# A change to a kernel

A Trainium2 kernel in Tile. Each change is traced through the code before it is run; then its result is given, and at the end why.

## The inputs

From the reference program:

~~~python
D_MODEL = 1024
BATCH = 1
SEQ = 512
DEPTH = 1
EPS = 1e-6
CONV_WIDTH = D_MODEL
CONV_K = 3
GDN_HEADS = 8
GDN_DK = 128
GDN_DV = 128
GDN_CONV_K = 4
GDN_CHUNK = 64
GDN_QK = GDN_HEADS * GDN_DK
GDN_VW = GDN_HEADS * GDN_DV
D_FF = 256 * ((8 * D_MODEL // 3 + 255) // 256)
FFN_CONV_K = 3
IN_SPLITS = (CONV_WIDTH, CONV_WIDTH, CONV_WIDTH, GDN_QK, GDN_QK, GDN_VW, GDN_VW, GDN_HEADS, GDN_HEADS, D_MODEL, D_MODEL)
IN_WIDTH = sum(IN_SPLITS)
kernel_name = "hybrid_shortconv_gdn_gated_merge_convffn"
_drawn_inputs = setup_inputs
def setup_inputs(seed: int = 0) -> dict:
    key = jax.random.key(seed)
    ks = jax.random.split(key, 16)
    f32 = jnp.float32
    nrm = lambda k, shape, scale: jax.random.normal(k, shape, f32) * scale
    x = jax.random.normal(ks[0], (BATCH, SEQ, D_MODEL), f32)
    norm_mix_g = 1.0 + nrm(ks[1], (DEPTH, D_MODEL), 0.02)
    w_in = nrm(ks[2], (DEPTH, D_MODEL, IN_WIDTH), D_MODEL ** -0.5)
    conv_a_w = nrm(ks[3], (DEPTH, CONV_K, CONV_WIDTH), CONV_K ** -0.5)
    gdn_conv_w = nrm(ks[4], (DEPTH, GDN_CONV_K, 2 * GDN_QK + GDN_VW), GDN_CONV_K ** -0.5)
    gdn_A_log = jnp.log(jax.random.uniform(ks[5], (DEPTH, GDN_HEADS), f32, 1.0, 16.0))
    dt = jnp.exp(jax.random.uniform(ks[6], (DEPTH, GDN_HEADS), f32, np.log(1e-3), np.log(1e-1)))
    gdn_dt_bias = dt + jnp.log(-jnp.expm1(-dt))
    gdn_norm_g = 1.0 + nrm(ks[7], (DEPTH, GDN_DV), 0.02)
    w_a_out = nrm(ks[8], (DEPTH, CONV_WIDTH, D_MODEL), CONV_WIDTH ** -0.5)
    w_b_out = nrm(ks[9], (DEPTH, GDN_VW, D_MODEL), GDN_VW ** -0.5)
    w_o = nrm(ks[10], (DEPTH, D_MODEL, D_MODEL), D_MODEL ** -0.5)
    norm_ffn_g = 1.0 + nrm(ks[11], (DEPTH, D_MODEL), 0.02)
    w_up = nrm(ks[12], (DEPTH, D_MODEL, 2 * D_FF), D_MODEL ** -0.5)
    ffn_conv_w = nrm(ks[13], (DEPTH, FFN_CONV_K, 2 * D_FF), FFN_CONV_K ** -0.5)
    w_down = nrm(ks[14], (DEPTH, D_FF, D_MODEL), D_FF ** -0.5)
    norm_final_g = 1.0 + nrm(ks[15], (D_MODEL,), 0.02)
    return {"x": x, "norm_mix_g": norm_mix_g, "w_in": w_in, "conv_a_w": conv_a_w,
            "gdn_conv_w": gdn_conv_w, "gdn_A_log": gdn_A_log, "gdn_dt_bias": gdn_dt_bias,
            "gdn_norm_g": gdn_norm_g, "w_a_out": w_a_out, "w_b_out": w_b_out, "w_o": w_o,
            "norm_ffn_g": norm_ffn_g, "w_up": w_up, "ffn_conv_w": ffn_conv_w, "w_down": w_down,
            "norm_final_g": norm_final_g}
def setup_inputs(seed=0):
    import zlib
    import numpy as np
    out = dict(_drawn_inputs(seed))
    spreads = {}
    factors = {'gdn_norm_g': 8.0, 'norm_ffn_g': 4.185, 'norm_final_g': 2.856}
    for name, (base, spread) in spreads.items():
        noise = np.random.default_rng([zlib.crc32(name.encode()), seed]).standard_normal(out[name].shape)
        drawn = base * np.exp(spread * noise) if base else spread * noise
        out[name] = __import__('jax').numpy.asarray(drawn.astype(out[name].dtype))
    for name, factor in factors.items():
        out[name] = (out[name] * factor).astype(out[name].dtype)
    return out
~~~

## The kernel

This version passes the check below. Parts that the changes do not touch are left out, as marked.

~~~python
from collections import deque
from contextlib import ExitStack
import concourse.bass as bass
import concourse.tile as tile
from concourse import mybir
from concourse.masks import make_identity
from concourse._compat import with_exitstack
F32 = mybir.dt.float32
F32R = mybir.dt.float32r
AF = mybir.ActivationFunctionType
ALU = mybir.AluOpType
PSUM = bass.MemoryType.PSUM
DRAM = bass.MemoryType.DRAM
P = 128
S = 512
NT = S // P
D = 1024
ND = D // P
H = 8
DFF = 2816
NF = DFF // P
NA = NF - ND
EPS = 1e-6
C_BG, C_CG, C_XV, C_Q, C_K, C_V, C_Z, C_GA, C_GB = range(0, 36, 4)
GW = 256
Y_V, Y_T, Y_G, Y_N, Y_E, SLAB = 4, 17, 16, 3, 4, 4
Y_F = (5,4,4,2)
WARM = 3
WQ = 11
class Task:
    def __init__(self, gen):
        self.gen, self.done, self.mark = gen, False, 0
    def step(self):
        if not self.done:
            got = next(self.gen, self)
            if got is self:
                self.done = True
            elif got is not None:
                self.mark = got
    def until(self, mark):
        while not self.done and self.mark < mark:
            self.step()
    def finish(self):
        while not self.done:
            self.step()
@with_exitstack
def layer_kernel(ctx, tc, x, norm_mix_g, w_in, w_ab, conv_a_w, gdn_conv_w, gdn_A_log, gdn_dt_bias,
                 gdn_norm_g, w_a_out, w_b_out, w_o, norm_ffn_g, w_up, ffn_conv_w, w_down,
                 norm_final_g, out):
    nc = tc.nc
    pe, act, dve, pool = nc.tensor, nc.scalar, nc.vector, nc.gpsimd
    x2 = x[0]
    out2 = out[0]
    ps = ctx.enter_context(tc.tile_pool(name="ps", bufs=8, space=PSUM))
    dram = ctx.enter_context(tc.tile_pool(name="dram", bufs=1, space=DRAM))
    const = ctx.enter_context(tc.tile_pool(name="const", bufs=1))
    wp = ctx.enter_context(tc.tile_pool(name="wp", bufs=2))
    cnt = [0]
    def nm(s):
        cnt[0] += 1
        return f"{s}{cnt[0]}"
    def bank():
        return ps.tile([P, 512], F32, tag="ps", name=nm("ps"))
    chains, mids, backs, evacs, splits, sums_of = (deque() for _ in range(6))
    nmm = [0]
    def advance(queue, n):
        while n and queue:
            queue[0].step()
            if queue[0].done:
                queue.popleft()
            else:
                n -= 1
    def tick():
        advance(backs, 1)
        advance(mids, 1)
        advance(chains, 1)
        advance(evacs, 2)
        advance(splits, 1)
        advance(sums_of, 1)
    def drain(queue):
        while queue:
            advance(queue, 1)
    def mm(o, a, b, start, stop, free=False):
        pe.matmul(o, lhsT=a, rhs=b, start=start, stop=stop, skip_group_check=free)
        nmm[0] += o.shape[-1]
        if nmm[0] >= SLAB * S:
            nmm[0] -= SLAB * S
            tick()
    KO = (0, 2, 4, 6, 1, 3, 5, 7)
    def mm3(o, pairs, first=True, free=False):
        n = len(pairs)
        for i, (ah, al, bh, bl) in enumerate(pairs):
            mm(o, ah, bl, first and i == 0, False, free)
            mm(o, al, bh, False, False, free)
        for i, (ah, al, bh, bl) in enumerate(pairs):
            mm(o, ah, bh, False, i == n - 1, free)
    class Block:
        def __init__(self, src, quarter=(4, P)):
            self.src, self.quarter = src, quarter
            self.raw, self.ready = None, False
            self.wh, self.wl = {}, {}
        def load(self):
            if self.raw is not None:
                return
            self.raw = wp.tile([P, 4, *self.quarter], F32, tag="raw", bufs=2, name=nm("raw"))
            nc.sync.dma_start(out=self.raw, in_=self.src())
        def part(self, name, src):
            wh = self.wh[name] = wp.tile([P, *self.quarter], F32R, tag="wh", bufs=WQ, name=nm("wh"))
            wl = self.wl[name] = wp.tile([P, *self.quarter], F32R, tag="wl", bufs=WQ, name=nm("wl"))
            act.copy(out=wh, in_=src)
            dve.tensor_tensor(out=wl, in0=src, in1=wh.bitcast(F32), op=ALU.subtract)
        def split(self):
            if self.ready:
                return
            self.ready = True
            for q in range(4):
                self.part(q, self.raw[:, q])
                yield
    class SumBlock(Block):
        def split(self):
# ... lines 121 to 124 left out
            def to(q, a, b, op):
                dve.tensor_tensor(out=r[q], in0=a, in1=b, op=op)
# ... lines 127 to 144 left out
            yield
    def run_jobs(jobs):
        jobs[1][0].load()
        for i, (block, use) in enumerate(jobs):
            Task(block.split()).finish()
            drain(splits)
            if i + 1 < len(jobs):
                splits.append(Task(jobs[i + 1][0].split()))
            if i + 2 < len(jobs):
                jobs[i + 2][0].load()
            use(block.wh, block.wl)
    def piece(w, j, k):
        hk = k // (ND // 2)
        return w[(0, 1)[hk] if j == 0 else (3, 2)[hk]][:, k % (ND // 2)]
    def products(o, wh, wl, j, x_, lo=0, hi=S, order=KO):
        mm3(o[:, lo:hi], [(piece(wh, j, k), piece(wl, j, k), x_[0][:, k, lo:hi], x_[1][:, k, lo:hi])
                          for k in order])
    def col_job(w, i, xs, consume, pre=None):
        def use(wh, wl):
            if pre:
                pre()
            x_ = xs() if callable(xs) else xs
            for j in range(GW // P):
                o = bank()
                products(o, wh, wl, j, x_)
                evacs.append(Task(consume(j, o)))
        return Block(lambda: w[i]), use
# ... lines 172 to 178 left out
        def to(i, dst, a, c):
            dve.tensor_tensor(out=dst, in0=a, in1=c, op=ALU.subtract)
            yield
            act.copy(out=ts[0][:, i], in_=dst)
            dve.tensor_tensor(out=ts[1][:, i], in0=dst, in1=ts[0][:, i].bitcast(F32), op=ALU.subtract)
            yield
            yield
# ... lines 186 to 189 left out
    def sum_job(w, i, xs, sums, consume, place, pre=None):
        def use(wh, wl):
            if pre:
                pre()
            drain(sums_of)
            x_, ts = xs() if callable(xs) else xs, sums()
            A, B, C = bank(), bank(), bank()
            L, R = slice(0, HS), slice(HS, S)
            dst = place()
            u, v = scratch("u"), scratch("v")
            def times(o, form, b, first):
                mm3(o, [(wh[form][:, k], wl[form][:, k], b[0][:, k], b[1][:, k]) for k in range(ND // 2)],
                    first, not first)
            def quarter(K, T):
                return [x_[e][:, K * 4:K * 4 + 4, T * HS:T * HS + HS] for e in range(2)]
            def t(i_):
                return [ts[e][:, i_] for e in range(2)]
            def s12():
                act.copy(out=u[:, L], in_=A[:, L])
                dve.tensor_tensor(out=u[:, R], in0=A[:, R], in1=u[:, L], op=ALU.add)
                yield
            def s43():
                dve.tensor_tensor(out=v.rearrange("p (t c) -> p t c", t=2),
                                  in0=B.rearrange("p (t c) -> p t c", t=2),
                                  in1=u[:, R].unsqueeze(1).broadcast_to([P, 2, HS]), op=ALU.add)
                yield
            def outs():
                dve.tensor_tensor(out=dst[:, HS:HS + S], in0=C, in1=v, op=ALU.add)
                yield
                dve.tensor_tensor(out=dst[:, HS + S:], in0=B[:, L], in1=v[:, R], op=ALU.add)
                yield
            def last():
                act.copy(out=dst[:, L], in_=A[:, L])
                yield
                for j in range(2):
                    yield from consume(j, dst[:, j * S:(j + 1) * S])
# ... lines 226 to 240 left out
    def split(dst, idx, src):
        act.copy(out=dst[0][:, idx], in_=src)
        dve.tensor_tensor(out=dst[1][:, idx], in0=src, in1=dst[0][:, idx].bitcast(F32), op=ALU.subtract)
    def conv(dst, src, wcol, taps):
        act.activation(out=dst, in_=src, func=AF.Copy, scale=wcol(taps - 1))
        for j in range(taps - 2, -1, -1):
            sh = taps - 1 - j
            dve.scalar_tensor_tensor(out=dst[:, sh:], in0=src[:, :S - sh], scalar=wcol(j),
                                     in1=dst[:, sh:], op0=ALU.mult, op1=ALU.add)
            yield
    ident = const.tile([P, P], F32, name="ident")
    make_identity(nc, ident)
    nhalf = const.tile([P, 8], F32, name="nhalf")
    pool.memset(nhalf, -0.5)
    phalf = const.tile([P, 8], F32, name="phalf")
    pool.memset(phalf, 0.5)
    wA = const.tile([P, P], F32, name="wA")
    wF = const.tile([P, 133], F32, name="wF")
    room = {}
    def scratch(tag):
        return room["pool"].tile([P, S], F32, tag=tag, bufs=2, name=nm(tag))
    def pair_out():
        return room["pool"].tile([P, 2 * S], F32, tag="o", bufs=room.get("o", 3), name=nm("o"))
    p1 = ExitStack()
    hp = p1.enter_context(tc.tile_pool(name="hp", bufs=1))
    hT = [hp.tile([P, ND, S], F32R, tag=f"h{i}", name=f"hT{i}") for i in range(2)]
    yb = hp.tile([P, ND, S], F32, name="yb")
    p2 = ExitStack()
    gs = p2.enter_context(tc.tile_pool(name="gs", bufs=1))
    small = lambda n: gs.tile([P, 32], F32, name=n)
    beta, negG, neG, eG, kdv, eGl = (small(n) for n in ("beta", "negG", "neG", "eG", "kdv", "eGl"))
    gtd = dram.tile([32, P], F32, name="gtd")
    ucd = [dram.tile([4, 8, 32, 32], F32, name=f"ucd{p}") for p in range(4)]
    tbd = [dram.tile([4, 8, 32, 32], F32, name=f"tbd{p}") for p in range(4)]
    k_block = Block(lambda: w_in[C_K])
    HS = S // 2
    def ab_products(o, lo, hi):
        for i in (0, 1):
            for k in KO:
                mm(o[0:32, lo:hi], ab2[:, k, :], hT[i][:, k, lo:hi], i == 0 and k == KO[0],
                   i == 1 and k == KO[-1])
    def ab_split():
        raw = ab_raw
        act.copy(out=ab2[:, :, 0:16], in_=raw)
        dve.tensor_tensor(out=ab2[:, :, 16:32], in0=raw, in1=ab2[:, :, 0:16].bitcast(F32), op=ALU.subtract)
    TTf = gs.tile([P, 8, P], F32, name="TTf")
    T64 = gs.tile([64, 8, 64], F32, name="T64")
    triu = gs.tile([P, P], F32, name="triu")
    ones = gs.tile([P, P], F32, name="ones")
    full = gs.tile([P, P], F32, name="mfull")
    mask16 = gs.tile([P, 32], F32, name="mask16")
    nlow = gs.tile([64, 16, 16], F32, name="nlow")
# ... lines 293 to 314 left out
    with tc.tile_pool(name="st1", bufs=1) as st1:
        rt = st1.tile([P, NT], F32, name="rt")
        ab2 = gs.tile([P, ND, 32], F32R, name="ab2")
        warm = st1.tile([P, S], F32, name="warm")
        dve.memset(warm, 0.0)
        act.activation(out=rt[:, 0:1], in_=nhalf[:, 0:1], func=AF.Exp)
        xts = []
        halves = [slice(0, D), slice(0, D // 2), slice(D // 2, D)]
        def load_x(t):
            xt = st1.tile([P, D], F32, tag="xt", bufs=4, name=nm("xt"))
            for sl in halves[:1] if t > 1 else halves[1:]:
                nc.sync.dma_start(out=xt[:, sl], in_=x2[t * P:(t + 1) * P, sl])
            xts.append(xt)
        load_x(0)
        load_x(1)
        wr = st1.tile([P, P], F32, name="wr")
# ... lines 331 to 333 left out
        ab_raw = st1.tile([P, ND, 16], F32, name="ab_raw")
# ... lines 335 to 338 left out
        dtb = gs.tile([P, H], F32, name="dtb")
        nc.sync.dma_start(out=dtb, in_=gdn_dt_bias[0].partition_broadcast(P))
        alg = gs.tile([P, H], F32, name="alg")
        nc.sync.dma_start(out=alg, in_=gdn_A_log[0].partition_broadcast(P))
        fr = ffn_conv_w.rearrange("o j (c p) -> (o j c) p", p=P)
        wr2 = st1.tile([66, P], F32, name="wr2")
        nc.sync.dma_start(out=wr2, in_=fr[0:66])
        wr3 = st1.tile([67, P], F32, name="wr3")
# ... lines 347 to 352 left out
        sst = st1.tile([P, 2 * NT], F32, name="sst")
        xrs = {}
        def norm_x(t):
            sq = st1.tile([P, D], F32, tag="sq", bufs=2, name=nm("sq"))
            parts = halves[:1] if t > 1 else halves[1:]
            for i, sl in enumerate(parts):
                acc = sst[:, 2 * t + i:2 * t + i + 1]
                act.activation(out=sq[:, sl], in_=xts[t][:, sl], func=AF.Square, accum_out=acc)
                if i:
                    dve.scalar_tensor_tensor(out=rt[:, t:t + 1], in0=acc, scalar=1.0 / D, in1=rt[:, t:t + 1],
                                             op0=ALU.mult, op1=ALU.add)
                else:
                    dve.tensor_scalar(rt[:, t:t + 1], acc, 1.0 / D, EPS, op0=ALU.mult, op1=ALU.add)
            pool.tensor_tensor(out=rt[:, t:t + 1], in0=rt[:, t:t + 1], in1=nhalf[:, 0:1], op=ALU.pow)
        def scale_x(t):
            xr = xrs[t] = st1.tile([P, D], F32, tag="xr", bufs=2, name=nm("xr"))
            for sl in halves[:1] if t > 1 else halves[1:]:
                dve.tensor_scalar(xr[:, sl], xts[t][:, sl], rt[:, t:t + 1], None, op0=ALU.mult)
        def turn_x(t, bs):
            for k in range(ND):
                c = (k % 2) * HS + (t % 2) * P
                pe.transpose(out=bs[k // 2][:, c:c + P], in_=xrs[t][:, k * P:(k + 1) * P], identity=ident)
        def out_x(lo, bs):
            for ks in ((0, 2, 4, 6), (1, 3, 5, 7)):
                for lw in range(2):
                    for k in ks:
                        g = wA[:, 120 + k:121 + k]
                        src = bs[k // 2][:, (k % 2) * HS:(k % 2 + 1) * HS]
                        hh = hT[0][:, k, lo:lo + HS]
                        if lw == 0:
                            act.activation(out=hh, in_=src, func=AF.Copy, scale=g)
                        else:
                            dve.scalar_tensor_tensor(out=hT[1][:, k, lo:lo + HS], in0=src, scalar=g,
                                                     in1=hh.bitcast(F32), op0=ALU.mult, op1=ALU.subtract)
        bs = [bank() for _ in range(ND // 2)]
        with tc.manual_schedule(engines={mybir.EngineType.DVE, mybir.EngineType.Activation, mybir.EngineType.Pool}):
            pe.transpose(out=po[:, 0:P], in_=wr, identity=ident)
            norm_x(0)
# ... lines 391 to 423 left out
    gd = p2.enter_context(tc.tile_pool(name="gd", bufs=1))
    def hn(ap):
        return ap.rearrange("p (h n) -> p h n", n=NT)
    def prep(pr):
        Dm = gd.tile([P, 8, P], F32, tag="Dm", name=nm("Dm"))
        nc.sync.dma_start(out=Dm, in_=gtd[8 * pr:8 * pr + 8, :].partition_broadcast(P))
        pool.affine_select(out=Dm, in_=Dm, compare_op=ALU.is_ge, fill=-1e30, base=0,
                           pattern=[[0, 8], [1, P]], channel_multiplier=-1)
        Dms[pr] = Dm
    def exps(pr):
        Dm = Dms[pr]
        for f in range(8):
            tc.keep_in_program_order(
                act.activation(out=Dm[:, f, :], in_=Dm[:, f, :], func=AF.Exp,
                               bias=negG[:, 8 * pr + f:8 * pr + f + 1]))
    Dms = {}
    def gates_chain(o):
        abT = gd.tile([P, S], F32, tag="cv", bufs=3, name="abT")[0:32]
# ... lines 442 to 447 left out
        abv = gd.tile([P, 16, NT], F32, name="abv")
        dve.tensor_copy(out=abv, in_=ab4[:, 16:32])
        dve.tensor_tensor(out=abv, in0=abv, in1=ab4[:, 0:16], op=ALU.add)
        T = lambda n: gd.tile([P, 32], F32, tag=n, name=nm(n))
        u, t, z, q, g = T("u"), T("t"), T("z"), T("q"), T("g")
        dve.tensor_tensor(out=hn(u), in0=abv[:, 0:8, :], in1=dtb.unsqueeze(2).broadcast_to([P, H, NT]), op=ALU.add)
        tc.keep_in_program_order(act.activation(out=hn(beta), in_=abv[:, 8:16, :], func=AF.Exp, scale=-1.0))
        tc.keep_in_program_order(act.activation(out=alg, in_=alg, func=AF.Exp))
        dve.tensor_scalar(t, u, -1.0, None, op0=ALU.mult)
        dve.tensor_tensor(out=t, in0=t, in1=u, op=ALU.min)
        tc.keep_in_program_order(act.activation(out=t, in_=t, func=AF.Exp))
        yield
        pool.tensor_scalar(beta, beta, 1.0, None, op0=ALU.add)
# ... lines 461 to 486 left out
        dve.tensor_tensor(out=kdv, in0=Gl, in1=G, op=ALU.subtract)
        act.activation(out=kdv, in_=kdv, func=AF.Exp)
        act.activation(out=eGl, in_=Gl, func=AF.Exp)
        act.activation(out=eG, in_=G, func=AF.Exp)
        dve.tensor_scalar(neG, eG, -1.0, None, op0=ALU.mult)
        yield
        o4 = bank()
        pe.transpose(out=o4[0:32, 0:P], in_=G, identity=ident)
        GT = gd.tile([32, P], F32, name="GT")
# ... lines 496 to 498 left out
    def use_ab():
        ab_products(o_ab, HS, S)
        chains.append(Task(gates_chain(o_ab)))
    def bc(ap, n):
        return ap.unsqueeze(2).broadcast_to([P, ap.shape[1], n])
    def flat(ap):
        return ap.rearrange("p f c -> p (f c)")
    VREAD, SCANNED = 1, 2
    def tl(n, b=1, shape=(P, 8, P)):
        return gd.tile(list(shape), F32, tag=n, bufs=b, name=nm(n))
    def turn(src):
        o = bank()
        for n in range(NT):
            pe.transpose(out=o[:, n * P:(n + 1) * P], in_=src[:, n * P:(n + 1) * P], identity=ident)
        return o, o.rearrange("p (n d) -> p n d", d=P)
    def front(pr, st):
# ... lines 515 to 519 left out
        Dm = Dms.pop(pr)
        ssk = tl("ssk", 2, (P, 8))
        kn = tl("kn", 2)
        junk = tl("junk", 1, (P, P))
        ap_, sk = tl("ap", 2, (P, 8)), tl("sk", 2, (P, 8))
        U, A = tl("U", 2), tl("A", 2)
        for h in range(2):
            o, ov = turn(kq[:, h, 0, :])
            yield
            for n in range(NT):
                act.activation(out=junk, in_=ov[:, n, :], func=AF.Square, accum_out=ssk[:, 4 * h + n:4 * h + n + 1])
            dve.tensor_tensor(out=kn[:, 4 * h:4 * h + 4], in0=ov,
                              in1=bc(kdv[:, c0 + 4 * h:c0 + 4 * h + 4], P), op=ALU.mult)
# ... lines 533 to 552 left out
        UB = tl("UB", 1, (64, 16, 16))
        TB = tl("TB", 1, (64, 16, 16))
        half = lambda d, e: d.rearrange("q f (e r) (g c) -> e g (q f) r c", e=2, g=2)[e, e]
        um = tl("um", 2, (P, 8, 32))
        for q in range(4):
            sl = slice(32 * q, 32 * q + 32)
# ... lines 559 to 567 left out
        yield
        vs, ssq = tl("vs", 2), tl("ssq", 2, (P, 8))
        for h in range(2):
            o, ov = turn(kq[:, h, 1, :])
            yield
            for n in range(NT):
                act.activation(out=junk, in_=ov[:, n, :], func=AF.Square, accum_out=ssq[:, 4 * h + n:4 * h + n + 1])
        for _ in range(Y_V):
            yield
# ... lines 577 to 584 left out
        dve.memset(TB.rearrange("p i j -> p (i j)")[:, ::17], 1.0)
        sub = tl("sub", 1, (64, 64))
        for j in range(1, 15):
            m = 15 - j
# ... lines 589 to 597 left out
            nc.sync.dma_start(out=half(tbd[pr], e), in_=TB[32 * e:32 * e + 32])
        if pr:
            mtask[pr - 1].finish()
        T = tl("T", 2, (P, 8, 32))
        for q in range(4):
            nc.sync.dma_start(out=T[32 * q:32 * q + 32], in_=tbd[pr][q].rearrange("f r c -> r f c"))
        mtask[pr] = Task(mid(pr, U, um, T, (pr, st, kn, A, ap_, vs, ssq)))
        mids.append(mtask[pr])
    def mid(pr, U, um, T, rest):
        for _ in range(Y_T):
            yield
        TT = tl("TT", 2, (P, 8, 32))
        dve.transpose(out=flat(TT), in_=flat(T))
        yield
        yield
        o = bank()
        for f in range(8):
            for q in range(4):
                sl = slice(32 * q, 32 * q + 32)
                pe.matmul(o[sl, 32 * f:32 * f + 32], lhsT=um[sl, f, :], rhs=T[sl, f, :], start=True, stop=True)
        Y = tl("Y", 2, (P, 8, 32))
        act.copy(out=flat(Y), in_=o[:, 0:256])
        yield
        yield
        o = bank()
        for f in range(8):
            for q in range(4):
                sl = slice(32 * q, 32 * q + 32)
                pe.matmul(o[sl, 32 * f:32 * f + 32], lhsT=TT[sl, f, :], rhs=Y[sl, f, :], start=True, stop=True)
        T2 = tl("T", 2, (P, 8, 32))
        dve.tensor_tensor(out=flat(T2), in0=flat(T), in1=o[:, 0:256], op=ALU.subtract)
        T = T2
        TT = tl("TT", 2, (P, 8, 32))
        dve.transpose(out=flat(TT), in_=flat(T))
        reach(pr - 1, SCANNED)
        for q in range(4):
            sl = slice(32 * q, 32 * q + 32)
            if q < 2:
                act.copy(out=T64[sl, :, sl], in_=T[sl])
        for q in (2, 3, 0, 1):
            sl = slice(32 * q, 32 * q + 32)
            pool.tensor_copy(out=TTf[sl, :, sl], in_=TT[sl])
        yield
        yield
        s0, s1 = slice(0, 32), slice(32, 64)
        qa = [slice(64 * b, 64 * b + 32) for b in range(2)]
        qb = [slice(64 * b + 32, 64 * b + 64) for b in range(2)]
        o = bank()
        for f in range(8):
            for b in range(2):
                pe.matmul(o[qb[b], 32 * f:32 * f + 32], lhsT=U[qa[b], f, qb[b]], rhs=T[qa[b], f, :],
                          start=True, stop=True)
        Y = tl("Y", 2, (P, 8, 32))
        for b in range(2):
            act.copy(out=flat(Y[qb[b]]), in_=o[qb[b], 0:256])
        yield
        yield
        o1, o2 = bank(), bank()
        for f in range(8):
            fs = slice(32 * f, 32 * f + 32)
            for b in range(2):
                pe.matmul(o1[qa[b], fs], lhsT=Y[qb[b], f, :], rhs=TT[qb[b], f, :], start=True, stop=True)
        for f in range(8):
            fs = slice(32 * f, 32 * f + 32)
            pe.matmul(o2[s1, fs], lhsT=TT[s1, f, :], rhs=Y[s1, f, :], start=True, stop=True)
        v32 = lambda a: a.rearrange("p (f c) -> p f c", c=32)
        act.activation(out=T64[s1, :, s0], in_=v32(o2[s1, 0:256]), func=AF.Copy, scale=-1.0)
        for b in (1, 0):
            act.activation(out=TTf[qa[b], :, qb[b]], in_=v32(o1[qa[b], 0:256]), func=AF.Copy, scale=-1.0)
        yield
        yield
        Y64 = tl("Y64", 1, (P, 8, 64))
        lo, hi = slice(0, 64), slice(64, 128)
        o = bank()
        for f in range(8):
            pe.matmul(o[hi, 64 * f:64 * f + 64], lhsT=U[lo, f, hi], rhs=T64[:, f, :], start=True, stop=True)
        act.copy(out=flat(Y64[hi]), in_=o[hi, :])
        yield
        yield
        o1 = bank()
        for f in range(8):
            pe.matmul(o1[lo, 64 * f:64 * f + 64], lhsT=Y64[hi, f, :], rhs=TTf[hi, f, hi], start=True, stop=True)
        act.activation(out=TTf[lo, :, hi], in_=o1[lo, :].rearrange("p (f c) -> p f c", c=64),
                       func=AF.Copy, scale=-1.0)
        ctask[pr] = Task(back(*rest))
        backs.append(ctask[pr])
    def back(pr, st, kn, A, ap_, vs, ssq):
        kq = st["kq"]
        c0 = 8 * pr
        col = lambda a, f: a[:, c0 + f:c0 + f + 1]
        junk = tl("junk", 1, (P, P))
        on = vs
        sso = tl("sso", 2, (P, 8))
        St = [None, None]
        for n in range(NT):
            sl = slice(n * P, (n + 1) * P)
            rs = []
            for h in range(2):
                f = h * 4 + n
                if n == 0:
                    rs.append(vs[:, f, :])
                    continue
                o = bank()
                pe.matmul(o[:, 0:P], lhsT=kq[:, h, 0, sl], rhs=St[h], start=True, stop=True)
                pe.matmul(o[:, P:2 * P], lhsT=kq[:, h, 1, sl], rhs=St[h], start=True, stop=True)
                r = tl("r", 4, (P, P))
                dve.scalar_tensor_tensor(out=r, in0=o[:, 0:P], scalar=col(neG, f), in1=vs[:, f, :],
                                         op0=ALU.mult, op1=ALU.add)
                act.activation(out=on[:, f, :], in_=o[:, P:2 * P], func=AF.Copy, scale=col(eG, f))
                rs.append(r)
            if n:
                yield
            vns = []
            for h in range(2):
                f = h * 4 + n
                o = bank()
                pe.matmul(o[:, 0:P], lhsT=TTf[:, f, :], rhs=rs[h], start=True, stop=True)
                vn = tl("vn", 4, (P, P))
                dve.tensor_scalar(vn, o[:, 0:P], ap_[:, f:f + 1], None, op0=ALU.mult)
                vns.append(vn)
            yield
            if n < NT - 1:
                for h in range(2):
                    f = h * 4 + n
                    o2 = bank()
                    pe.matmul(o2[:, 0:P], lhsT=kn[:, f, :], rhs=vns[h], start=True, stop=True)
                    S2 = tl("S", 4, (P, P))
                    if n == 0:
                        dve.tensor_copy(out=S2, in_=o2[:, 0:P])
                    else:
                        dve.scalar_tensor_tensor(out=S2, in0=St[h], scalar=col(eGl, f), in1=o2[:, 0:P],
                                                 op0=ALU.mult, op1=ALU.add)
                    St[h] = S2
            for h in range(2):
                f = h * 4 + n
                o = bank()
                pe.matmul(o[:, 0:P], lhsT=A[:, f, :], rhs=vns[h], start=True, stop=True)
                if n == 0:
                    act.copy(out=on[:, f, :], in_=o[:, 0:P])
                else:
                    dve.tensor_tensor(out=on[:, f, :], in0=on[:, f, :], in1=o[:, 0:P], op=ALU.add)
                act.activation(out=junk, in_=on[:, f, :], func=AF.Square, accum_out=sso[:, f:f + 1])
            yield
        yield SCANNED
        fac = tl("fac", 2, (P, 8))
        dve.tensor_scalar(ssq, ssq, EPS, EPS * P, op0=ALU.add, op1=ALU.mult)
        dve.scalar_tensor_tensor(out=fac, in0=sso, scalar=1.0 / P, in1=ssq, op0=ALU.mult, op1=ALU.add)
        pool.tensor_tensor(out=fac, in0=fac, in1=nhalf, op=ALU.pow)
        for _ in range(Y_N):
            yield
        while "z" not in st:
            yield
        for h in range(2):
            for n in range(NT):
                f = h * 4 + n
                dve.tensor_scalar(on[:, f, :], on[:, f, :], fac[:, f:f + 1], None, op0=ALU.mult)
            yield
            yield
            o, ov = turn(on[:, 4 * h:4 * h + 4].rearrange("p n d -> p (n d)"))
            yo = yb[:, 2 * pr + h, :]
            dve.scalar_tensor_tensor(out=yo, in0=o, scalar=ng, in1=yo, op0=ALU.mult, op1=ALU.mult)
    ctask, ftask, mtask = {}, {}, {}
    def reach(p, mark):
        if p < 0:
            return
        if p not in ctask:
            ftask[p].finish()
            mtask[p].finish()
        for e in range(p):
            ctask[e].finish()
        ctask[p].until(mark)
    def pair_jobs(pr):
        st = {}
        def qkv(which, j, o):
            c = gd.tile([P, S], F32, tag="cv", bufs=3, name=nm("cv"))
            yield from conv(c, o, gdn_w(which * 8 + 2 * pr + j), 4)
            if which == 1 and j == 0:
                reach(pr - 2, 99)
                st["kq"] = gd.tile([P, 2, 2, S], F32, tag="kq", bufs=2, name=nm("kq"))
                st["kqs"] = hp.tile([P, 2, 2, 2, S], F32R, tag="s", name=nm("kqs"))
            if which == 2 and j == 0:
                if pr:
                    ftask[pr - 1].until(VREAD)
                st["vT"] = gd.tile([P, 2, S], F32, tag="vT", name=nm("vT"))
            dst = (lambda: st["kq"][:, j, 1, :], lambda: st["kq"][:, j, 0, :], lambda: st["vT"][:, j, :])[which]()
            act.activation(out=dst, in_=c, func=AF.Silu)
            yield
            if which < 2:
                hi, lo = (st["kqs"][:, i, j, 1 - which, :] for i in range(2))
                act.copy(out=hi, in_=dst)
                dve.tensor_tensor(out=lo, in0=dst, in1=hi.bitcast(F32), op=ALU.subtract)
                yield
            if which == 2 and j == 1:
                st["v"] = True
            if which == 0 and j == 1:
                ftask[pr] = Task(front(pr, st))
                chains.append(ftask[pr])
        def zc(j, o):
            act.activation(out=yb[:, 2 * pr + j, :], in_=o, func=AF.Silu)
            if j == 1:
                st["z"] = True
            yield
        def first_k(wh, wl):
            use_ab()
            for j in range(2):
                products(o_k[j], wh, wl, j, hT, HS, S)
                evacs.append(Task(qkv(1, j, o_k[j])))
        return [(k_block, first_k) if pr == 0 else col_job(w_in, C_K + pr, hT, lambda j, o: qkv(1, j, o)),
                col_job(w_in, C_Q + pr, hT, lambda j, o: qkv(0, j, o)),
                col_job(w_in, C_V + pr, hT, lambda j, o: qkv(2, j, o)),
                col_job(w_in, C_Z + pr, hT, zc)]
    jobs = []
    for p in range(4):
        jobs += pair_jobs(p)
    jobs.insert(14, jobs.pop(11))
    sgb = []
    def gb_use(g):
        def c(j, o):
            if not sgb:
                sgb.append(hp.tile([P, ND, S], F32, tag="s", name="sgb"))
            act.activation(out=sgb[0][:, 2 * g + j, :], in_=o, func=AF.Sigmoid)
            yield
        return c
    for g in range(4):
        jobs.append(col_job(w_in, C_GB + g, hT, gb_use(g)))
    p3 = ExitStack()
    st = {}
    held = {}
    def open_conv():
        drain(evacs)
        drain(chains)
        drain(mids)
        drain(backs)
        p2.close()
        sc = st["sc"] = p3.enter_context(tc.tile_pool(name="sc", bufs=1, side="right"))
        st["ts"] = [sc.tile([P, 4, 4, HS], F32R, tag=f"t{i}", name=f"ts{i}") for i in range(2)]
        st["ya"] = sc.tile([P, ND, S], F32, name="ya")
        room["pool"] = sc
        sums_of.append(Task(activation_sums(hT, st["ts"], sc.tile([P, ND, S], F32, tag="mixa", name="xf"))))
    def open_mix():
        st["mixa"] = st["sc"].tile([P, ND, S], F32, tag="mixa", name="mixa")
    def tmp(tag, bufs=2):
        return st["sc"].tile([P, S], F32, tag=tag, bufs=bufs, name=nm(tag))
    def cg_c(g):
        def c(j, o):
            if j == 0:
                held[g] = pair_out()
            act.copy(out=held[g][:, j * S:(j + 1) * S], in_=o)
            yield
        return c
    def cg_place(g):
        def p():
            held[g] = pair_out()
            return held[g]
        return p
    def nothing(j, o):
        return
        yield
    def xv_c(g):
        def c(j, o):
            m = 2 * g + j
            u = held[g][:, j * S:(j + 1) * S]
            dve.tensor_tensor(out=u, in0=o, in1=u, op=ALU.mult)
            c_ = tmp("c", 4)
            yield from conv(c_, u, ca_w(m), 3)
            held["c", m] = c_
        return c
    def bg_c(g):
        def c(j, o):
            m = 2 * g + j
            dve.tensor_tensor(out=st["ya"][:, m, :], in0=o, in1=held.pop(("c", m)), op=ALU.mult)
            yield
        return c
    hsums = lambda: st["ts"]
    for g in range(4):
        if g == 0:
            jobs += [col_job(w_in, C_CG + g, hT, cg_c(g), open_conv),
                     col_job(w_in, C_XV + g, hT, xv_c(g)),
                     col_job(w_in, C_BG + g, hT, bg_c(g))]
        else:
            jobs += [sum_job(w_in, C_CG + g, hT, hsums, nothing, cg_place(g)),
                     sum_job(w_in, C_XV + g, hT, hsums, xv_c(g), pair_out) if g == 3 else
                     col_job(w_in, C_XV + g, hT, xv_c(g)),
                     sum_job(w_in, C_BG + g, hT, hsums, bg_c(g), pair_out)]
    def ga_c(g):
        def c(j, o):
            act.activation(out=st["mixa"][:, 2 * g + j, :], in_=o, func=AF.Sigmoid)
            yield
        return c
    def ga_place(g):
        return lambda: st["mixa"][:, 2 * g:2 * g + 2, :].rearrange("p k n -> p (k n)")
    def wa_c(g):
        def c(j, o):
            m = 2 * g + j
            dve.tensor_tensor(out=st["mixa"][:, m, :], in0=o, in1=st["mixa"][:, m, :], op=ALU.mult)
            yield
        return c
    def split_ya():
        st["yas"] = [st["sc"].tile([P, ND, S], F32R, tag=f"t{i}", name=f"yas{i}") for i in range(2)]
        for k in range(ND):
            split(st["yas"], k, st["ya"][:, k, :])
            yield
    def split_yb():
        st["yb"] = [hp.tile([P, ND, S], F32R, tag=f"h{i}", name=f"yb{i}") for i in range(2)]
        for k in range(ND):
            split(st["yb"], k, yb[:, k, :])
            yield
    def start_split_ya():
        drain(evacs)
        splits.append(Task(split_ya()))
    def start_split_yb():
        drain(splits)
        drain(evacs)
        evacs.append(Task(split_yb()))
    for g in range(4):
        if g < 3:
            jobs.append(sum_job(w_in, C_GA + g, hT, hsums, ga_c(g), ga_place(g), open_mix if g == 0 else None))
        else:
            jobs.append(col_job(w_in, C_GA + g, hT, ga_c(g), start_split_ya))
    for g in range(4):
        jobs.append(col_job(w_a_out, g, lambda: st["yas"], wa_c(g), start_split_yb if g == 0 else None))
    def wb_c(g):
        def c(j, o):
            m = 2 * g + j
            if m == 0:
                st["mix"] = [st["sc"].tile([P, ND, S], F32R, tag=f"t{i}", name=f"mix{i}") for i in range(2)]
            t = tmp("t")
            dve.tensor_tensor(out=t, in0=o, in1=sgb[0][:, m, :], op=ALU.mult)
            dve.tensor_tensor(out=t, in0=t, in1=st["mixa"][:, m, :], op=ALU.add)
            yield
            split(st["mix"], m, t)
            yield
        return c
    for g in range(4):
        jobs.append(col_job(w_b_out, g, lambda: st["yb"], wb_c(g), (lambda: drain(evacs)) if g == 0 else None))
    def row_jobs(w, nk, xs, finish, pre, early, each=None):
        ng_ = nk // 2
        acc = []
        ws = {}
        def part(g, t):
            ts_ = slice(t * P, (t + 1) * P)
            x_ = xs(g)
            wh, wl = ws[g]
            for hf in range(2):
                for kk in range(2):
                    k = 2 * g + kk
                    xh, xl = x_[0][:, kk, ts_], x_[1][:, kk, ts_]
                    q = 2 * kk + hf
                    mm(acc[t][hf], xl, wh[q], k == 0, False)
                    mm(acc[t][hf], xh, wl[q], False, False)
                    mm(acc[t][hf], xh, wh[q], False, k == nk - 1)
        def use(g, wh, wl):
            ws[g] = (wh, wl)
            if g == 0:
                pre()
                acc.extend([bank() for _ in range(2)] for _ in range(NT))
            if each and g < ng_ - 1:
                each(g)
            if g < ng_ - 2:
                for t in range(NT):
                    part(g, t)
            elif g == ng_ - 2:
                if early:
                    part(g, NT - 1)
                part(g, 0)
            else:
                for t in range(NT):
                    if 0 < t and not (early and t == NT - 1):
                        part(g - 1, t)
                    part(g, t)
                    finish(t, acc[t])
        return [(Block(lambda g=g: w[g].rearrange("p k (h n) -> p (k h) n", h=2), (512,)), (lambda wh, wl, g=g: use(g, wh, wl))) for g in range(ng_)]
    p7 = ExitStack()
    fins = []
    def open_o():
        drain(evacs)
        p1.close()
        fp = ctx.enter_context(tc.tile_pool(name="fp", bufs=1))
        st["x1"] = fp.tile([P, NT, D], F32, name="x1")
        st["h2"] = [fp.tile([P, ND, S], F32R, name=f"h2{i}") for i in range(2)]
        s7 = st["s7"] = p7.enter_context(tc.tile_pool(name="s7", bufs=2))
        gff = st["gff"] = s7.tile([P, D], F32, name="gff", bufs=1)
        nc.sync.dma_start(out=gff, in_=norm_ffn_g[0].partition_broadcast(P))
        for t in range(NT):
            nc.sync.dma_start(out=st["x1"][:, t, :], in_=x2[t * P:(t + 1) * P, :])
    def fin1(t, acc):
        s7, x1, h2 = st["s7"], st["x1"], st["h2"]
        ss = s7.tile([P, 2], F32, tag="ss", name=nm("ss"))
        hn_ = s7.tile([P, D], F32, tag="hn", name=nm("hn"))
        for hf in range(2):
            sl = slice(hf * 512, (hf + 1) * 512)
            dve.tensor_tensor(out=x1[:, t, sl], in0=x1[:, t, sl], in1=acc[hf], op=ALU.add)
            act.activation(out=hn_[:, sl], in_=x1[:, t, sl], func=AF.Square, accum_out=ss[:, hf:hf + 1])
        r = s7.tile([P, 1], F32, tag="r", name=nm("r"))
        dve.tensor_tensor(out=r, in0=ss[:, 0:1], in1=ss[:, 1:2], op=ALU.add)
# ... lines 993 to 1012 left out
        fins.append(Task(later()))
        chains.append(fins[-1])
    jobs += row_jobs(w_o, ND, lambda g: [e[:, 2 * g:2 * g + 2] for e in st["mix"]], fin1, open_o, True)
    gates = {}
    def open_up():
        p7.close()
        p3.close()
        up = st["up"] = ctx.enter_context(tc.tile_pool(name="up", bufs=1, side="right"))
        cvp = st["cvp"] = ctx.enter_context(tc.tile_pool(name="cvp", bufs=2))
        room["pool"], room["o"] = cvp, 2
        st["ts"] = [up.tile([P, 4, 4, HS], F32R, tag=f"t{i}", name=f"us{i}") for i in range(2)]
        st["aT"] = [up.tile([P, NA, S], F32, name="aTa")]
        xf = up.tile([P, ND, S], F32, tag="late", name="xf2")
        st["gfn"] = cvp.tile([P, D], F32, name="gfn", bufs=1)
        nc.sync.dma_start(out=st["gfn"], in_=norm_final_g.partition_broadcast(P))
        return xf
    def ffn(m):
        if m < NA:
            return st["aT"][0][:, m, :]
        if len(st["aT"]) == 1:
            st["aT"].append(st["up"].tile([P, NF - NA, S], F32, tag="late", name="aTb"))
        return st["aT"][1][:, m - NA, :]
    def split_ffn(k):
        if "as" not in st:
            st["as"] = [st["up"].tile([P, 8, S], F32R, tag=f"t{i}", name=f"as{i}") for i in range(2)]
        split(st["as"], k % 8, ffn(k))
    def gate_c(g):
        def c(j, o):
            m = 2 * g + j
            t = st["cvp"].tile([P, S], F32, tag="g", bufs=4, name=nm("g"))
            yield from conv(t, o, ff_w(m), 3)
            act.activation(out=t, in_=t, func=AF.Silu)
            gates[m] = t
            yield
        return c
    def val_c(g):
        def c(j, o):
            m = 2 * g + j
            t = st["cvp"].tile([P, S], F32, tag="v", bufs=2, name=nm("v"))
            yield from conv(t, o, ff_w(NF + m), 3)
            dve.tensor_tensor(out=ffn(m), in0=t, in1=gates.pop(m), op=ALU.mult)
            yield
        return c
    first = []
    def first_gate(wh, wl):
        first.append((wh, wl))
    def first_val(wh, wl):
        first.append((wh, wl))
        h2 = st["h2"]
        os_ = [[bank(), bank()], [bank(), bank()]]
        for lo in (0, HS):
            for f in fins[lo // P:lo // P + 2]:
                f.finish()
            if lo:
                xf = open_up()
            for i, (wh, wl) in enumerate(first):
                for j in range(2):
                    products(os_[i][j], wh, wl, j, h2, lo, lo + HS, range(ND))
                    if lo:
                        evacs.append(Task((gate_c, val_c)[i](0)(j, os_[i][j])))
        sums_of.append(Task(activation_sums(h2, st["ts"], xf)))
    for g in range(NF // 2):
        def up_job(i, c, plain):
            if plain:
                return col_job(w_up, i, lambda: st["h2"], c)
            return sum_job(w_up, i, lambda: st["h2"], hsums, c, pair_out)
        gj = up_job(g, gate_c(g), g < 2 or g == NF // 2 - 1)
        vj = up_job(NF // 2 + g, val_c(g), True)
        jobs += [(gj[0], first_gate), (vj[0], first_val)] if g == 0 else [gj, vj]
    def fin2(t, acc):
        cvp, x1 = st["cvp"], st["x1"]
        ss = cvp.tile([P, 2], F32, tag="ss", name=nm("ss"))
        y = pair_out()
        r = cvp.tile([P, 1], F32, tag="r", name=nm("r"))
        halves = [slice(hf * 512, (hf + 1) * 512) for hf in range(2)]
        for hf, sl in enumerate(halves):
            dve.tensor_tensor(out=x1[:, t, sl], in0=x1[:, t, sl], in1=acc[hf], op=ALU.add)
            act.activation(out=acc[hf], in_=x1[:, t, sl], func=AF.Square, accum_out=ss[:, hf:hf + 1])
            dve.tensor_tensor(out=y[:, sl], in0=x1[:, t, sl], in1=st["gfn"][:, sl], op=ALU.mult)
            if hf == 0:
                dve.tensor_scalar(r, ss[:, 0:1], 1.0 / D, EPS, op0=ALU.mult, op1=ALU.add)
        dve.scalar_tensor_tensor(out=r, in0=ss[:, 1:2], scalar=1.0 / D, in1=r, op0=ALU.mult, op1=ALU.add)
        pool.tensor_tensor(out=r, in0=r, in1=nhalf[:, 0:1], op=ALU.pow)
        dve.tensor_scalar(y[:, halves[0]], y[:, halves[0]], r, None, op0=ALU.mult)
        act.activation(out=y[:, halves[1]], in_=y[:, halves[1]], func=AF.Copy, scale=r)
        for sl in halves:
            nc.sync.dma_start(out=out2[t * P:(t + 1) * P, sl], in_=y[:, sl])
    def ahead(g):
        for kk in range(2):
            split_ffn(2 * g + kk)
            yield
    def open_down():
        drain(evacs)
        Task(ahead(0)).finish()
    def down_x(g):
        return [e[:, 2 * g % 8:2 * g % 8 + 2] for e in st["as"]]
    jobs += row_jobs(w_down, NF, down_x, fin2, open_down, False, lambda g: splits.append(Task(ahead(g + 1))))
    run_jobs(jobs)
    drain(chains)
_INS = ['x', 'norm_mix_g', 'w_in', 'w_ab', 'conv_a_w', 'gdn_conv_w', 'gdn_A_log', 'gdn_dt_bias', 'gdn_norm_g',
        'w_a_out', 'w_b_out', 'w_o', 'norm_ffn_g', 'w_up', 'ffn_conv_w', 'w_down', 'norm_final_g']
_OUTS = [((1, 512, 1024), 'float32')]
def laid_out(inputs):
    import numpy as np
    def cols(w):
        b = w.reshape(ND, P, -1, 2, P).transpose(2, 1, 3, 0, 4)
        b = np.concatenate([b[:, :, 0], np.roll(b[:, :, 1], ND // 2, axis=2)], axis=2)
        return np.ascontiguousarray(b.reshape(-1, P, 2 * ND, P))
    def rows(w):
        return np.ascontiguousarray(w.reshape(-1, 2, P, D).transpose(0, 2, 1, 3))
    a = {k: np.asarray(v) for k, v in inputs.items()}
    w = a["w_in"][0]
    a["w_in"] = cols(np.concatenate([w[:, :7168], w[:, 7184:]], axis=1))
    a["w_ab"] = np.ascontiguousarray(w[:, 7168:7184].reshape(ND, P, 16).transpose(1, 0, 2))
    for n in ("w_a_out", "w_b_out", "w_up"):
        a[n] = cols(a[n][0])
    for n in ("w_o", "w_down"):
        a[n] = rows(a[n][0])
    return a
def kernel(**inputs):
    import numpy as _np
    import concourse.bacc as _bacc
    import concourse.tile as _tile
    from concourse import mybir as _mybir
    from concourse.bass_utils import run_bass_kernel_spmd as _run
    inputs = laid_out(inputs)
    nc = _bacc.Bacc("TRN2", target_bir_lowering=False, num_devices=1, dynamic_dma_scratch_size=1024)
    arrays, args = {}, []
    for name in _INS:
        a = _np.ascontiguousarray(inputs[name])
        arrays[f"in_{name}_dram"] = a
        args.append(nc.dram_tensor(f"in_{name}_dram", a.shape, _mybir.dt.from_np(a.dtype), kind="ExternalInput").ap())
    for i, (shape, dtype) in enumerate(_OUTS):
        dt = _mybir.dt.from_np(_np.dtype(dtype))
        args.append(nc.dram_tensor(f"out_{i}_dram", shape, dt, kind="ExternalOutput").ap())
    with _tile.TileContext(nc) as tc:
        layer_kernel(tc, *args)
    r = _run(nc, [arrays], core_ids=[0])
    got = tuple(r.results[0][f"out_{i}_dram"] for i in range(len(_OUTS)))
    return got[0]
~~~

## The check

Each version is built for the chip and then run in the instruction-level simulator with its race detector on. The run must end, and the outputs must be finite and agree with the reference within bounds. A version can fail by a data race, a semaphore race, a deadlock, NaN or inf, wrong values, a read of memory that it has not written, or a refusal by the build. The simulator fills memory that was never written with NaN and refuses most reads of bytes that still belong to an earlier tile. Tile gives a tile its slot at its first write; tiles of one tag take their slots in the order in which the code first writes them, while other ready work may be reordered; a deadlock over slots is found when the kernel is built.

## Change 1, to the kernel above

~~~diff
--- before.py
+++ after.py
@@ -685,7 +685,7 @@
         kq = st["kq"]
         c0 = 8 * pr
         col = lambda a, f: a[:, c0 + f:c0 + f + 1]
-        junk = tl("junk", 1, (P, P))
+        junk = tl("junkb", 1, (P, P))
         on = vs
         sso = tl("sso", 2, (P, 8))
         St = [None, None]
@@ -1107,8 +1107,9 @@
     def down_x(g):
         return [e[:, 2 * g % 8:2 * g % 8 + 2] for e in st["as"]]
     jobs += row_jobs(w_down, NF, down_x, fin2, open_down, False, lambda g: splits.append(Task(ahead(g + 1))))
-    run_jobs(jobs)
-    drain(chains)
+    with tc.manual_schedule(engines={mybir.EngineType.DVE, mybir.EngineType.Activation}):
+        run_jobs(jobs)
+        drain(chains)
 _INS = ['x', 'norm_mix_g', 'w_in', 'w_ab', 'conv_a_w', 'gdn_conv_w', 'gdn_A_log', 'gdn_dt_bias', 'gdn_norm_g',
         'w_a_out', 'w_b_out', 'w_o', 'norm_ffn_g', 'w_up', 'ffn_conv_w', 'w_down', 'norm_final_g']
 _OUTS = [((1, 512, 1024), 'float32')]
~~~

### Trace

1. The diff, hunk by hunk.
   - Hunk 1: `junk` in `back` moves from tag `junk` to tag `junkb`, bufs 1, [P, P] F32, so pool `gd` gains one 512-byte slot per partition.
   - Hunk 2: `run_jobs(jobs)` and `drain(chains)` go inside `tc.manual_schedule` for DVE and Activation. No operand, bank or index changes. All DVE and ACT work of the jobs now keeps the emitted order; PE, Pool and DMA are not named.

2. Hunk 1: does anyone read `junkb` unwritten? It is only the `out` of the Square; `accum_out` carries the value. Its new name also ends the sharing with `front`'s `junk`. With one slot, `back`'s first write between two `front` writes would sit on ACT ahead of the `front` write that must come before the release. The rename removes that wait. The 512 bytes are small, and the pool total cannot be formed because parts of `front` and `gates_chain` are left out.

3. Hunk 2 raises one question per rotating tag: is a tile first written, in emitted order, before the last use of the tile whose slot it needs, with that last use depending on ACT or DVE work emitted later?
   - `kn`, `A`, `vs`, `U` (bufs 2): `reach(pr - 2, 99)` in `qkv` emits all of `back(pr-2)` before `front(pr)` starts. Closed.
   - `S` (bufs 4): the n=2 tile takes an n=0 slot, last read by the n=1 update emitted before it. Closed.
   - `T`: `mtask[pr - 1].finish()` precedes the next `T`. Closed.
   - `g` (bufs 4) and `v` (bufs 2): `evacs` steps only `queue[0]`, so the consumers stay in order. Closed.

4. Tag `wh`/`wl`, `WQ = 11`, four parts per plain block. In an ordinary plain job four tiles are in use and four are being split: 8 of 11.

5. Last `w_o` job (g=3): `part(g - 1, t)` keeps g=2's four tiles, g=3 has four, and the next block's split wants four: 12 against 11. The twelfth ACT copy waits for `part(2, 2)` on PE. That matmul reads `mix` and weights already split, into `acc` banks taken at g=0, so it needs no later ACT or DVE work. PE is free to run it. This wait ends.

6. `first_gate` and `first_val`. `first_gate` only appends `(wh, wl)`, so gate 0's four tiles stay live. At the next iteration `Task(block.split()).finish()` emits val 0's four: 8 live. `run_jobs` then appends the split of the next job, gate g=1, which is plain because `g < 2`: four more, 12 against 11.

7. When is that fourth part emitted? `splits` advances once per tick, one part per step. A tick comes every `SLAB * S` = 2048 columns. A `products` call over HS=256 columns has 24 matmuls, 6144 columns, so 3 ticks. The `lo = 0` trip has four calls, 12 ticks. Parts 0, 1, 2 take the three spare slots at ticks 1 to 3; part 3 comes at tick 4, inside the second call of `lo = 0`.

8. What frees a slot for part 3? Each gate 0 and val 0 piece is read in both trips: j=0 reads pieces 0 and 1, j=1 reads 3 and 2, at `lo = 0` and again at `lo = HS`. The earliest release therefore follows a `lo = HS` product, which reads `h2` columns 256 to 511. Those are the row tiles of `fins[2]` and `fins[3]`.

9. Are those two finished by tick 4? The body of `later` is left out. `for f in fins[lo // P:lo // P + 2]: f.finish()` completes 0 and 1 before the trip; 2 and 3 are force-finished only after all 12 ticks. `chains` makes at most four non-finishing steps by tick 4, taking `fins[2]` first. Both would be complete only if what remains of the two holds at most three yields. Between `fin1(2)` and `fin1(3)` lie only three ticks, probably spent on earlier `fins`. A staged normalisation, transpose and split task would have more.

10. The consequence: `act.copy(out=wh, in_=src)` for part 3 heads ACT; the split of `h2` for t=3 (helper `split` starts with `act.copy`, if `later` uses it) stands behind it. Part 3 waits for the `lo = HS` product, which waits for `h2`, which waits for ACT behind part 3. Before the change ACT could run the `h2` work first. DVE meets the same with `wl`. The other order-sensitive tile, `hn` (bufs 2) in `fin1`, hangs on the same left-out lines.

11. Weighing. Values and addresses are unchanged, and ordering alone makes no wrong number. The slot cycle at gate 1's fourth weight part follows from printed counts, 12 tiles against 11, and needs only that `later` have more than a yield or two. A slot cycle is reported at build. Space is a remote second. The forecast is a deadlock.

Verdict before the run: it deadlocks (chance of passing: 13 in 100).

### Result

The version deadlocked.

~~~text
DeadlockException: Deadlock detected!
Tile wh1125_6749 (needed by I-6751, InstTensorCopy from kernel.py::110) is waiting for a slot of tag 'wh' of pool 'wp' (bufs=11); all of that tag's slots are held by wh1079_6507, wh1081_6515, wh1083_6523, wh1088_6543, wh1104_6669, wh1106_6673, wh1108_6677, wh1110_6681, wh1117_6699, wh1119_6711, wh1122_6730.
Tile raw1132_6956 (needed by I-6957, InstDMACopy from kernel.py::106) is waiting for a slot of tag 'raw' of pool 'wp' (bufs=2); all of that tag's slots are held by raw1103_6667, raw1112_6685.
If the tiles on a line above must be live at the same time, raise bufs= for their tag or give some of them another tag.
  line 1149, in kernel: with _tile.TileContext(nc) as tc:
~~~

## Trying a fix

Steps 6 to 10 found it. `wh1079`, `wh1081`, `wh1083`, `wh1088` are gate 0, `wh1104` to `wh1110` val 0, and `wh1117`, `wh1119`, `wh1122` gate 1's first parts; `wh1125` is the twelfth. Its split must follow the `fins` work of the `lo = HS` trip.

~~~diff
--- before.py
+++ after.py
@@ -1061,4 +1061,5 @@
         h2 = st["h2"]
         os_ = [[bank(), bank()], [bank(), bank()]]
+        ahead_split = splits.popleft()
         for lo in (0, HS):
             for f in fins[lo // P:lo // P + 2]:
@@ -1066,4 +1067,5 @@
             if lo:
                 xf = open_up()
+                splits.append(ahead_split)
             for i, (wh, wl) in enumerate(first):
                 for j in range(2):
~~~

Gate 1's split now starts after all `fins` are emitted. Its fourth part falls in the second `lo = HS` call; the first has read pieces 0 and 1, so their slots need only PE. `WQ` stays 11: a twelfth slot adds 4 KiB per partition over both tags, and the `sc` phase is nearly full. The main risk is a later slot cycle in the FFN's sum jobs, whose splits are partly left out. A pass is likelier than not. Chance of passing: 73 in 100.

The patched version passed the check.

The pass confirms that splitting gate 1 behind all `fins` removes the cycle, and no later slot cycle was found when the kernel was built; the patched version was not run on a chip. The patch cures the fault but gives up splitting gate 1 during the `lo = 0` trip, its first three parts included, which had slots and did not have to wait. Both the failing and the patched version contain hunk 1, so the runs do not show whether it is needed.

## Why change 1 failed

Slots of a tag are taken in the order in which the code writes the tiles. Once an engine must keep that order too, a write that waits for a slot holds back all later work on that engine, so the release must not need any of it. The rule comes from the printed statement on slots and from `manual_schedule` in change 1. Before it, the same count met `WQ = 11`, but ACT and DVE were free to run the later `h2` work first.

On a chip. The build stops while the instructions are being ordered, so no program exists and nothing reaches a chip.

The trace in hindsight. The forecast was right. Steps 6 to 8 decided it, and they hold. In step 11 "addresses are unchanged" is loose, since by step 1 `back`'s `junk` moves to a slot of its own. Steps 9 and 10 rested on the left-out `later`; the deadlock bears them out without showing those lines, and so does the pass once gate 1's split follows `fins`. Step 5's wait ended as stated, since the build got past the last `w_o` job.

To carry over. When engines are newly held to program order, count for each rotating tag the tiles live at every write, blocks kept for a second pass included. Where the count exceeds `bufs`, check that the release needs no work emitted later on those engines.
